# A change to a kernel

A Trainium2 kernel in raw Bass. Each change is traced through the code before it is run; then its result is given, and at the end why.

## The inputs

From the reference program:

~~~python
D_MODEL = 1024
BATCH = 1
SEQ = 512
DEPTH = 1
MEM_LEN = 256
D_MIX = D_MODEL
HEAD_DIM = 64
SG_WIDTH = D_MIX // 2
SG_GROUPS = SG_WIDTH // HEAD_DIM
SG_CHUNK = 128
NSA_WIDTH = D_MIX - SG_WIDTH
NSA_HEADS = NSA_WIDTH // HEAD_DIM
NSA_KV_HEADS = 2
NSA_GROUP = NSA_HEADS // NSA_KV_HEADS
KV_WIDTH = NSA_KV_HEADS * HEAD_DIM
N_BRANCH = 3
CMP_BLOCK = 32
CMP_STRIDE = 16
CMP_HIDDEN = 256
SLC_BLOCK = 64
SLC_TOPK = 16
WINDOW = 512
Q_BLOCK = 128
FORCE_SCORE = 1e4
IN_COLS = 2 * SG_WIDTH + NSA_WIDTH + 6 * KV_WIDTH + NSA_HEADS * N_BRANCH
MEM_HEADS = 4
MEM_HEAD_DIM = 128
D_FF = 4 * D_MODEL
EPS = 1e-6
DEPTH_2 = 2
CTX_LEN = 256
GRID_W = 64
BLOCK = 128
WINDOW_2 = 128
ROPE_BASE = 10000.0
NEG_INF = -1e30
H_A = 8
HKV_A = 2
G_A = H_A // HKV_A
HD_A = 64
SCALE_A = HD_A ** -0.5
H_B = 8
Q_LORA = 384
KV_LORA = 256
NOPE_B = 64
ROPE_B = 32
V_B = 64
SCALE_B = (NOPE_B + ROPE_B) ** -0.5
W_C = 512
CONV_K = 3
W_BRANCH = 512
D_IN = sum(IN_SIZES)
_drawn_inputs = setup_inputs
def setup_inputs(seed=0):
    out = dict(first_inputs(seed))
    for name, value in second_inputs(seed + 1).items():
        if name != "x":
            out[name + "_2"] = value
    return out
def setup_inputs(seed=0):
    import zlib
    import numpy as np
    out = dict(_drawn_inputs(seed))
    spreads = {}
    factors = {'sg_ln_g': 3.626,
     'sg_ln_b': 8.0,
     'q_norm_g': 4.827,
     'k_norm_g': 4.498,
     'cmp_b1': 4.65,
     'cmp_b2': 2.822,
     'norm_mem_g': 8.0,
     'mem_kv_norm_g': 8.0,
     'mem_q_norm_g': 8.0,
     'mem_k_norm_g': 8.0,
     'ctx_2': 3.513,
     'b_mod_2': 5.667,
     'g_post_2': 4.857,
     'sink_2': 8.0,
     'g_qa_2': 8.0,
     'w_qb_2': 3.324,
     'g_kva_2': 8.0}
    for name, (base, spread) in spreads.items():
        noise = np.random.default_rng([zlib.crc32(name.encode()), seed]).standard_normal(out[name].shape)
        drawn = base * np.exp(spread * noise) if base else spread * noise
        out[name] = jnp.asarray(drawn.astype(out[name].dtype))
    for name, factor in factors.items():
        out[name] = (out[name] * factor).astype(out[name].dtype)
    return out
~~~

## The kernel

This version passes the check below. Parts that the changes do not touch are left out, as marked.

~~~python
from contextlib import ExitStack
from dataclasses import dataclass
from typing import Any, Callable
import numpy as np
import concourse.bass as bass
from concourse import mybir
F32 = mybir.dt.float32
F32R = mybir.dt.float32r
BF16 = mybir.dt.bfloat16
ACT = mybir.ActivationFunctionType
ALU = mybir.AluOpType
AX = mybir.AxisListType
# ... lines 13 to 15 left out
NC = 256
NT = NX + NC
# ... lines 18 to 42 left out
    def done(self, name, *key):
        assert (name, *key) not in self.table, (name, key)
        home = HOME.get(name, name)
        self.count[home] = self.count.get(home, 0) + 1
        self.table[(name, *key)] = self.count[home]
        return self.sem(home), 1
# ... lines 49 to 52 left out
    def at(self, name, *key):
        return self.sem(HOME.get(name, name)), self.known[(name, *key)] if self.known else 1
class Ring:
    def __init__(self, n, known):
        self.order, self.free, self.where, self.known = list(range(n)), [()] * (n + 1), {}, known
# ... lines 58 to 62 left out
        before, self.free[i] = self.free[i], freed
# ... lines 64 to 70 left out
class Block:
# ... lines 72 to 81 left out
    def of(self, W):
# ... lines 83 to 86 left out
    rows, at = {}, [0, 0, 0]
# ... lines 88 to 99 left out
def const_arrays():
    p = np.arange(128)
    parts = []
# ... lines 103 to 115 left out
    rb = np.zeros((128, 96))
# ... lines 117 to 146 left out
def weight_blocks(I, C):
# ... lines 148 to 152 left out
    def cut(name, src, part=None, kt=8):
# ... lines 154 to 170 left out
    W = I["w_in"][0]
# ... lines 172 to 203 left out
    at = 12
# ... lines 205 to 217 left out
    for l in range(2):
        W = I["w_in_2"][l]
# ... lines 220 to 222 left out
        for half in range(2):
# ... lines 224 to 256 left out
def drain(steps):
    for _ in steps:
        pass
# ... lines 260 to 266 left out
def build(nc, I, C, out, known):
    ctx = ExitStack()
    with ctx:
        marks = Marks(nc, ctx, known and known["marks"])
        done, landed, at = marks.done, marks.landed, marks.at
        rings = {name: Ring(n, known and known[name]) for name, n in
                 (("ps", 4), ("sa", 4), ("sd", 3), ("rb", 2), ("rs", 4), ("sx", 2))}
        ps, sa, sd, rb, rs, sx = rings.values()
        blocks = weight_blocks(I, C)
        split = [b for b in blocks if b.split]
        of = {}
# ... lines 278 to 285 left out
        def sb(name, *shape, dt=F32, scope=ctx):
            return scope.enter_context(nc.sbuf_tensor(name, list(shape), dt))
        HH, HL = sb("HH", 128, 8, NT, dt=F32R), sb("HL", 128, 8, NT, dt=F32R)
# ... lines 289 to 292 left out
        SA = [sb(f"SA{i}", 128, NT) for i in range(4)]
        SD = [sb(f"SD{i}", 128, NT) for i in range(3)]
        with ExitStack() as sk:
            KVLl = sb("KVLl", 128, 2, NT, dt=F32R, scope=sk)
        RB = [sb(f"RB{i}", 128, NT) for i in range(2)]
        RS, GX = sb("RS", 128, 5, 8), sb("GX", 128, 8)
# ... lines 299 to 362 left out
        with ExitStack() as s2:
            AC, QS = [sb(f"AC{i}", 128, NT, scope=s2) for i in range(2)], sb("QS", 128, 8, scope=s2)
# ... lines 365 to 368 left out
        rows, _ = vec_layout()
# ... lines 370 to 378 left out
        def P(*key):
            return PS[ps[key]]
# ... lines 381 to 391 left out
        TURNS = {0: {"x": (0, NX, 0), "c": (NX, NC, 1)}, 1: {"x": (0, 256, 0), "c": (256, 256, 0)}}
        LATE = (4, 5, 6, 7, 0, 1, 2, 3)
        def beside(late, early):
            early = iter(early)
            for _ in late:
                next(early, None)
            drain(early)
        nts = (NT, NX)
        def unit(qk, span, parts, m, put, ready=(), gate=None, first=True, last=True, rowmask=False,
                 masks=(), sink=None, lies=None, factor=None, late=()):
# ... lines 402 to 432 left out
        def b_units(l, half):
            units = []
            for p in range(2):
                for n in range(nts[l] // 128):
                    for e in range(2):
# ... lines 438 to 442 left out
                        units.append(unit(qk, (128 * c0, 768),
                                          [(c * 128, 128, VB[:, c, i * 64:(i + 1) * 64]) for c in range(c0, 6)], 64, (h // 2, n),
                                          [("qr", l, half, i), ("kbr", l, half, i)],
                                          late=[("vb", l, half, 0), ("vb", l, half, 1)] if (p, n) == (0, 0) else [],
                                          factor=QN[:, n:n + 1]))
            return fresh(units)
        def a_units(l):
            units = []
            for p in range(4):
                for n in range(nts[l] // 128):
                    kvh = p // 2
                    for h in (2 * p, 2 * p + 1):
# ... lines 455 to 460 left out
                        parts = [(128 + 128 * c, 128, V(4 + c)) for c in range(2)]
                        wl = 0
                        if n < 4:
                            b0, b1 = max(0, n - 1), min(4, n + 2)
                            wl = (b1 - b0) * 128
# ... lines 466 to 476 left out
        class Attention:
# ... lines 478 to 495 left out
            def S(self, u):
# ... lines 497 to 516 left out
        class Pairs:
# ... lines 518 to 524 left out
            def S(self, u):
# ... lines 526 to 547 left out
        def tensor_program(pe):
            def slot(key, *freed):
                i, before = ps.take(key if isinstance(key, tuple) else (key,), *freed)
                for m in before:
                    pe.wait_ge(*at(*m))
                return PS[i]
            def whole(b):
                pe.wait_ge(*at("wl", b.s))
                return WH[b.s % NH], WL[b.s % NH]
# ... lines 557 to 559 left out
            def linear(name, x, width, freed, ready=None, parts=None, pace=0, after=None, cut=0, to=None):
                for b in of[name] if parts is None else [of[name][p] for p in parts]:
                    for c in range(0, b.cols, 128):
                        j, m = 2 * b.part + c // 128, min(128, b.cols - c)
                        n = width(j) if callable(width) else width
                        if pace:
                            yield
                        D = slot((to or name, j), *freed(j))
                        if c == 0:
                            wh, wl = whole(b)
                        for k in range(b.kt):
                            if pace and k and k % pace == 0:
                                yield
                            if ready is not None and j == 0:
                                for r in ready(k):
                                    pe.wait_ge(*at(*r))
                            xh, xl = x(k)
                            h, lo = wh[:, k, c:c + m], wl[:, k, c:c + m]
                            d = n if cut and k >= cut else 0
                            first, last = k in (0, cut), k in (b.kt - 1, cut - 1)
                            for o, w in cols_of(n):
                                pe.matmul(D[0:m, d + o:d + o + w], h, xh[:, o:o + w], start=first, stop=False)
                                pe.matmul(D[0:m, d + o:d + o + w], h, xl[:, o:o + w], start=False, stop=False)
                            for o, w in cols_of(n):
                                t = pe.matmul(D[0:m, d + o:d + o + w], lo, xh[:, o:o + w], start=False, stop=last)
                        t.then_inc(*done("lin", to or name, j))
                        if after is not None:
                            after(j)
            def linear_sides(name, tiles, n, freed, ready):
                b = of[name][0]
                Ds, (wh, wl) = {}, whole(b)
                for s, (o, w) in enumerate(cols_of(n)):
                    for j in range(tiles):
# ... lines 593 to 595 left out
                        for k in range(b.kt):
# ... lines 597 to 600 left out
                            xh, xl = HH[:, k, o:o + w], HL[:, k, o:o + w]
# ... lines 602 to 606 left out
            def linear_pair(name, x, n, freed, ready):
                b = of[name][0]
                Ds = [slot((name, j), *freed(j)) for j in range(2)]
                wh, wl = whole(b)
                for k in range(b.kt):
                    for r in ready(k):
                        pe.wait_ge(*at(*r))
                    xh, xl = x(k)
                    for j, D in enumerate(Ds):
                        h, lo = (w[:, k, 128 * j:128 * j + 128] for w in (wh, wl))
                        for o, w in cols_of(n):
                            pe.matmul(D[:, o:o + w], h, xh[:, o:o + w], start=k == 0, stop=False)
                            pe.matmul(D[:, o:o + w], h, xl[:, o:o + w], start=False, stop=False)
                        for o, w in cols_of(n):
                            t = pe.matmul(D[:, o:o + w], lo, xh[:, o:o + w], start=False, stop=k == b.kt - 1)
                        if k == b.kt - 1:
                            t.then_inc(*done("lin", name, j))
            def linear_tok(b, x, ready, ntok, *freed, pace=0):
                D = slot((b.name, b.part), *freed)
                wh, wl = whole(b)
                for i in range(ntok):
                    for k in range(8):
# ... lines 629 to 632 left out
                        xh, xl = (a[:, i * 128:(i + 1) * 128] for a in x(k))
                        to = D[:, i * 256:(i + 1) * 256]
# ... lines 635 to 650 left out
            def add_columns(D, c0, n, src, first, last):
                for c in range(n // 128):
                    t = pe.matmul(D[:, c0 + c:c0 + c + 1], src[:, c * 128:(c + 1) * 128], cm("ones")[:, 0:1],
                                  start=first and c == 0, stop=last,
                                  skip_group_check=True)
                return t
# ... lines 657 to 689 left out
            def soft(A, u):
                un, S = A.units[u], A.S(u)
# ... lines 692 to 702 left out
            def turn(A, u):
                parts, src = A.units[u]["parts"], A.pb(u)
# ... lines 705 to 808 left out
            def mod_step(i):
# ... lines 810 to 814 left out
                W = loaded(b)
# ... lines 816 to 867 left out
            def hidden(kv):
                D = slot(("cmph", kv), ("hpre", kv))
                pe.wait_ge(*at("fb", kv))
                for u in range(2):
                    W = loaded(of[f"cw{kv}"][u])
# ... lines 873 to 876 left out
            def second(kv):
# ... lines 878 to 887 left out
                W = loaded(of[f"cx{kv}"][0])
# ... lines 889 to 951 left out
            drain(linear("wo", hx(NX), NX, lambda j: [("xa", j)],
                         lambda k: [("hl_p", "am", k)] if k < 4 else [low("bt", k - 4)], cut=4,
                         after=lambda j: norm_between("bt", 4, j)))
# ... lines 955 to 959 left out
            drain(linear("mq", hx(NX), NX, lambda j: [("qmr", j)], lambda k: [low("n2", k)], after=norm_of_head))
# ... lines 961 to 970 left out
            drain(linear("mo", lambda k: (oh[:, k, :], ol[:, k, :]), NX, lambda j: [("xm", j)],
# ... lines 972 to 980 left out
            for g in range(4):
                for h in range(4):
                    drain(linear(f"f{g}", hx(NX), NX, lambda j: [("fr", g, j)], (lambda k: [low("n3", k)]) if g == 0 else None, [h],
                                 after=(lambda j: norm_between("n3", 8, j)) if g == 0 else None))
                    mod_next()
                for h in range(4):
                    drain(linear(f"e{g}", lambda k: (FH[:, k, :], FL[:, k, :]), NX, lambda j: [("xf", g, j)],
# ... lines 988 to 990 left out
            for l in range(2):
# ... lines 992 to 997 left out
                def rope(key, *freed):
                    return slot(("rope", l, *key), *freed)
                queries = lambda j: [("qll", l, j)]
                if l == 0:
                    linear_pair("ql0", hx(NT), nt, queries, ready)
                    drain(linear("ql0", hx(NT), nt, queries, parts=[1]))
                    def query_sums(j):
                        if j == 0:
# ... lines 1006 to 1012 stand in the diff
                    next(tile)
                    next(tile)
                    spread_columns("o0c", NC)
                    spread_columns("h1c", NC)
# ... lines 1017 to 1023 stand in the diff
                D = rope(("k",), ("rt", l, "k"))
                pe.wait_ge(*at("kl", l))
                pe.matmul(D[0:96, 0:512], cm("rotB")[0:96, :], KL[0:96, 0:512], start=True, stop=True).then_inc(*done("rot", l, "k"))
                for half in range(2):
                    ps.order = [0, 1, 2, 3]
                    b = of[f"wqb{l}"][half]
                    wh, wl = (b.of(w) for w in whole(b))
                    for i in range(4):
                        D = slot(("qb", l, half, i), ("qbc", l, half, i))
                        for k in range(3):
                            if half + i == 0:
                                pe.wait_ge(*at("qll", l, k))
                            h, lo = wh[:, k, i * 96:(i + 1) * 96], wl[:, k, i * 96:(i + 1) * 96]
# ... lines 1037 to 1044 left out
                    b = of[f"wkvb{l}"][half]
                    wh, wl = (b.of(w) for w in whole(b))
# ... lines 1047 to 1062 left out
                    for g in range(2):
                        D = slot(("vb", l, half, g), ("vb", l, half, g))
                        for i in range(3):
                            to, tok = D[:, i * 256:(i + 1) * 256], slice((3 * g + i) * 128, (3 * g + i + 1) * 128)
# ... lines 1067 to 1072 left out
                def merge(b):
                    drain(linear(f"z{b}{l}", hx(NT), nt, lambda j: [("zm", b, l, j)]))
                    for u in range(4):
                        drain(linear(f"g{b}{l}", hx(NT), nt, lambda j: [("gate", b, l, j)], parts=[u]))
                        drain(linear(f"b{b}{l}", lambda k: (YH[:, k, 0:nt], YL[:, k, 0:nt]), nt, lambda j: [("mm", b, l, j)],
                                     lambda k: [("yl", b, l, k)], [u]))
                merge(1)
                def turn_tile(j):
# ... lines 1081 to 1083 left out
                    pe.matmul(D[:, 0:512], cm("rotA"), SA[sa[src]][:, 0:512], start=True, stop=True).then_inc(*done("rot", l, *key))
# ... lines 1085 to 1090 left out
                ps.order = [0, 1, 2, 3]
                for i, _ in enumerate(linear(f"kq{l}", hx(NT), lambda j: nt if 0 < j < 5 else NT,
# ... lines 1093 to 1097 left out
                drain(linear(f"cc{l}", hx(NT), nt, lambda j: [("cc_", l, j)]))
                drain(linear(f"uc{l}", hx(NT), nt, lambda j: [("uc_", l, j)]))
                drain(linear(f"bc{l}", hx(NT), nt, lambda j: [("bc_", l, j)]))
                merge(2)
                def half(side):
                    o, n, _ = TURNS[l][side]
                    return lambda k: (HH[:, k, o:o + n], HL[:, k, o:o + n])
# ... lines 1105 to 1126 stand in the diff
                    ps.order = [0, 1]
                def turn_out(side, h):
                    for i in (0, 1) if side == "x" else (2, 3):
                        ps.order = [{("x", 0): 3, ("x", 1): 2, ("c", 0): h, ("c", 1): 3 - h}[side, i % 2]]
                        D = slot(("out", h, i), ("out_a" if i % 2 == 0 else "out_d", h, i))
                        for f in range(4):
                            if i % 2 == 0:
                                pe.wait_ge(*at("xt_d" if f == 3 else "xt_p", 1, side, 4 * h + f))
                            t = pe.transpose(D[:, f * 128:(f + 1) * 128], XTc[:, 4 * h + f, i * 128:(i + 1) * 128], cm("ident"))
                        t.then_inc(*done("tr", "out", h, i))
# ... lines 1137 to 1147 stand in the diff
                    elif j == 5:
                        spread_columns("o1x", 256)
# ... lines 1150 to 1160 stand in the diff
                turn_out("c", h)
        def scalar_program(act):
            def taken(ring, bufs, key, *freed):
                i, before = ring.take(key, *freed)
                for m in before:
                    act.wait_ge(*at(*m))
                return bufs[i]
            def split_hi(s):
# ... lines 1169 to 1172 left out
                act.activation(b.of(WH[s % NH]), b.of(WB[b.n % NW]), ACT.Copy).then_inc(*done("wh", s))
            def begin(name, part=0):
                for s in lead[of[name][part].n]:
                    split_hi(s)
            def sq(N, f, src, ready, freed=None, k1=128, last=None):
                n = src.shape[-1]
                if N in ("x", "bt", "mq1") and f == 0:
                    D = RB[rb.pin(N, 2)[0]]
                elif f == 0 and freed is not None:
                    D = taken(rb, RB, N, freed)
# ... lines 1183 to 1187 left out
                act.activation(D[0:k1, 0:n], src, ACT.Square).then_inc(*done("sq", N, f))
            def root(N, n, size, freed=None):
                w = n // 128
                D = RS[:, rs.pin(N, 4)[0], :] if N == "x" else taken(rs, [RS[:, i, :] for i in range(4)], N, ("nbc", N))
                act.wait_ge(*at("nsum", N))
                act.activation(D[:, 0:w], P("norm", N)[:, 0:w], ACT.Sqrt, bias=EP[:, 0:1], scale=1.0 / size).then_inc(*done("nroot", N))
            def root_wide(N, n, size):
                act.wait_ge(*at("nsum", N))
                act.activation(RB[rb[N]][:, 0:n], P("norm", N)[:, 0:n], ACT.Sqrt, bias=EP[:, 0:1], scale=1.0 / size).then_inc(*done("nroot", N))
# ... lines 1197 to 1204 left out
            def to_tok(name, j, m, n):
                D = taken(sa, SA, ("tok", name), ("tr", "tok", name))
                src = name if name == "gt" else {"v": "kv" + name[1:], "va": "kq" + name[2:]}[name.rstrip("01")]
                act.wait_ge(*at("lin", src, j))
# ... lines 1209 to 1214 left out
            def attend(A, after_put=None, fill=()):
                fill = iter(fill)
                for s in range(A.n + 4):
                    u = s - 3
                    if 0 <= u < A.n:
                        parts = A.units[u]["parts"]
# ... lines 1221 to 1249 left out
            def attend_pairs(A, after_put, fill):
                fill = iter(fill)
                for s in range(A.steps + 3):
# ... lines 1253 to 1260 left out
                    if 0 <= s - 2 < A.steps:
                        u = 2 * s - 4
                        parts = A.units[u]["parts"]
# ... lines 1264 to 1469 left out
            def high(g, j):
                act.wait_ge(*at("fsq", g, j))
                if g and j == 0:
                    act.wait_ge(*at("lin", f"e{g - 1}", 7))
                act.activation(FH[:, j, :], SD[sd["f", g, j]][:, 0:512], ACT.Copy).then_inc(*done("fh", g, j))
# ... lines 1475 to 1500 left out
            for l in range(2):
# ... lines 1502 to 1505 left out
                for f in range(8) if l == 0 else ():
                    D = SD[sd["hn", f"h{l}", f]]
# ... lines 1508 to 1518 left out
                    if f == 1:
                        begin(f"ql{l}")
                if l == 0:
# ... lines 1522 to 1529 stand in the diff
                    if j == 2:
                        if l == 1:
                            out_roots("c")
                        begin(f"ql{l}", 1)
                        if l == 1:
                            inputs = next_high("c")
                            for _ in range(4):
                                next(inputs)
                    act.wait_ge(*at("lin", f"ql{l}", j))
                    act.activation(QLh[:, j, 0:nt], P(f"ql{l}", j)[:, 0:nt], ACT.Copy, scale=LS[:, 2, j:j + 1]).then_inc(*done("qlh", l, j))
                    sq(f"qn{l}", j, P(f"ql{l}", j)[:, 0:nt], ("lin", f"ql{l}", j), ("nsum", f"qn{l}"))
# ... lines 1541 to 1546 left out
                for j in range(2):
                    if j % 2:
                        act.wait_ge(*at("lin", f"kvl{l}", j))
                        act.activation(KVL[:, j, :], P(f"kvl{l}", j)[:, 0:NT], ACT.Copy).then_inc(*done("kvr_a", l, j))
                    sq(f"kvn{l}", j, KVL[:, j, :], ("kvr_a" if j % 2 else "kvr_d", l, j), ("nsum", f"kvn{l}"))
                    if j == 0:
                        act.wait_ge(*at("nsum", f"qn{l}"))
# ... lines 1554 to 1557 left out
                act.wait_ge(*at("lin", f"kr{l}", 0))
# ... lines 1559 to 1616 left out
                def q_in(j):
                    D = taken(sa, SA, ("qa", l, j), ("ql", l, 2 * j + 1))
                    act.wait_ge(*at("lin", f"kq{l}", j + 1))
# ... lines 1620 to 1622 left out
                act.wait_ge(*at("lin", f"kq{l}", 0))
# ... lines 1624 to 1649 left out
                for j in range(4):
                    if j % 2 == 0:
                        begin(f"cc{l}", j // 2)
                    act.wait_ge(*at("lin", f"cc{l}", j))
# ... lines 1654 to 1662 left out
                act.wait_ge(*at("ml_p", l, 6))
                act.wait_ge(*at("ml_d", l, 7))
                act.dma_start(XTc[:, :, :], XD[:, :, :]).then_inc(*landed("unspill", l + 1))
                N = f"o{l}"
                act.activation(TL[:, :], EP[:, :], ACT.Sqrt)
                def out_tile(side, i, j):
                    o, n, s_ = TURNS[l][side]
# ... lines 1670 to 1682 stand in the diff
                    n = TURNS[0][side][1]
                    H = f"h1{side}"
                    root(f"o0{side}", n, 1024)
                    D = taken(rs, [RS[:, i, :] for i in range(4)], H, ("nbc", H))
                    act.wait_ge(*at("uv", side, 3))
                    act.activation(D[:, 0:n // 128], D[:, 0:n // 128], ACT.Sqrt, bias=EP[:, 0:1], scale=1.0 / 1024).then_inc(*done("nroot", H))
                def next_high(side):
                    o, n, s_ = TURNS[0][side]
                    H = f"h1{side}"
                    for f in range(8):
                        D, shift = SD[sd["hn", H, f]], MOD[:, 1, f, s_:s_ + 1]
                        if f in LOW_IN_POOL:
                            act.wait_ge(*at("hm", H, f))
                            act.activation(D[:, 0:n], D[:, 0:n], ACT.Identity, bias=shift).then_inc(*done("hb", H, f))
                            act.wait_ge(*at("hb", H, f))
                            act.activation(HH[:, f, o:o + n], D[:, 0:n], ACT.Copy).then_inc(*done("hh", H, f))
                        else:
                            act.wait_ge(*at("hn", H, f))
                            act.activation(HH[:, f, o:o + n], D[:, 0:n], ACT.Identity, bias=shift).then_inc(*done("hh", H, f))
                        if side == "c" and f % 2:
                            act.wait_ge(*at("xt_p", 0, "x", f))
# ... lines 1704 to 1722 stand in the diff
                            yield
                        for h in range(2):
                            yield
                            yield
                            act.wait_ge(*at("tr", "out", h, 0))
                            act.activation(ot[:, 0, h * 512:(h + 1) * 512], P("out", h, 0)[:, 0:512], ACT.Copy).then_inc(*done("out_a", h, 0))
                for j in range(8):
# ... lines 1730 to 1736 stand in the diff
                act.activation(ot[:, 2, h * 512:(h + 1) * 512], P("out", h, 2)[:, 0:512], ACT.Copy).then_inc(*done("out_a", h, 2))
        def vector_program(dve):
            def taken(key, *freed):
                i, before = sd.take(key, *freed)
                for m in before:
                    dve.wait_ge(*at(*m))
                return SD[i]
            def begin(name, part=0):
                for s in lead[of[name][part].n]:
                    split_lo(s)
            def split_lo(s):
                b = split[s]
                dve.wait_ge(*at("wh", s))
                dve.tensor_tensor(b.of(WL[s % NH]), b.of(WB[b.n % NW]), b.of(WH[s % NH]).bitcast(F32), ALU.subtract).then_inc(*done("wl", s))
# ... lines 1751 to 1753 left out
            def inverse_wide(N, n):
                dve.wait_ge(*at("nroot", N))
                dve.reciprocal(RB[rb[N]][:, 0:n], RB[rb[N]][:, 0:n]).then_inc(*done("nrec", N))
# ... lines 1757 to 1793 left out
            def attend(A, fill=()):
                fill = iter(fill)
                for s in range(A.n + 4):
# ... lines 1797 to 1830 left out
                    if 0 <= u < A.n:
                        parts = A.units[u]["parts"]
# ... lines 1833 to 1846 left out
            def attend_pairs(A, fill):
                fill = iter(fill)
                for s in range(A.steps + 3):
# ... lines 1850 to 1869 left out
                    if 0 <= s - 2 < A.steps:
                        u = 2 * s - 3
                        parts = A.units[u]["parts"]
# ... lines 1873 to 1969 left out
            def blocks_of(kv):
                for h in range(2):
                    for e in range(2):
                        src = kcraw[h * 64:h * 64 + 64, kv, :].rearrange("p (n j e) -> p n j e", e=2, j=8)
                        for hh in range(2):
                            to = Fb[e * 64:e * 64 + 64, 8 * hh:8 * hh + 8, h * 31:h * 31 + 31]
# ... lines 1976 to 2193 left out
            for g in range(4):
# ... lines 2195 to 2205 left out
                for j in range(8):
                    if j % 2 == 0:
                        begin(f"e{g}", j // 2)
                    dve.wait_ge(*at("lin", f"e{g}", j))
# ... lines 2210 to 2220 left out
            for l in range(2):
# ... lines 2222 to 2230 left out
                def low_parts(f):
                    for N, o, n, s_ in sides:
                        dve.wait_ge(*at("hh", N, f))
                        dve.scalar_tensor_tensor(HL[:, f, o:o + n], SD[sd["hn", f"h{l}", f]][:, o:o + n], MOD[:, l, f, s_:s_ + 1],
                                                 HH[:, f, o:o + n].bitcast(F32), ALU.add, ALU.subtract).then_inc(*done("hl_d", N, f))
                for f in range(8) if l == 0 else ():
                    dve.wait_ge(*at("xf", 3, 7))
                    D = taken(("hn", f"h{l}", f), ("hl_p", f"h{l}", f) if f in LOW_IN_POOL else ("hl_d", f"h{l}c", f))
# ... lines 2239 to 2241 left out
                    if f and f - 1 not in LOW_IN_POOL:
                        low_parts(f - 1)
# ... lines 2244 to 2251 stand in the diff
                dve.tensor_scalar(LS[:, 2, 0:3], VC[:, r // 128, r % 128:r % 128 + 3], SC_B, None, ALU.mult).then_inc(*done("gqa", l))
                dve.wait_ge(*at("gqa", l))
                for j in range(3):
                    if j == 2:
                        if l == 1:
                            next_sums("c")
                        begin(f"ql{l}", 1)
                        if l == 1:
                            inputs = next_inputs("c")
                            for _ in range(4):
                                next(inputs)
                    dve.wait_ge(*at("sq", f"qn{l}", j))
                    dve.scalar_tensor_tensor(QLl[:, j, 0:nt], P(f"ql{l}", j)[:, 0:nt], LS[:, 2, j:j + 1], QLh[:, j, 0:nt].bitcast(F32),
# ... lines 2265 to 2269 left out
                dve.wait_ge(*at("lin", f"kvl{l}", 0))
# ... lines 2271 to 2293 left out
                def m_low(j):
                    dve.wait_ge(*at("mh", l, j))
                    dve.tensor_tensor(HL[:, j, 0:nt], M[:, j, 0:nt], HH[:, j, 0:nt].bitcast(F32), ALU.subtract).then_inc(*done("ml_d", l, j))
# ... lines 2297 to 2357 left out
                dve.wait_ge(*at("lin", f"b0{l}", 7))
# ... lines 2359 to 2361 left out
                for j in range(4):
# ... lines 2363 to 2365 left out
                    dve.wait_ge(*at("lin", f"uc{l}", j))
# ... lines 2367 to 2379 left out
                for j in range(4):
# ... lines 2381 to 2383 left out
                    dve.wait_ge(*at("lin", f"bc{l}", j))
                    dve.tensor_tensor(Y[:, j, 0:nt], Y[:, j, 0:nt], P(f"bc{l}", j)[:, 0:nt], ALU.mult).then_inc(*done("bc_", l, j))
                merge(2)
                m_low(7)
                N = f"o{l}"
# ... lines 2389 to 2398 stand in the diff
                    o, n, _ = TURNS[0][side]
                    N, H, w, c = f"o0{side}", f"h1{side}", n // 128, o // 128
                    inverse(N, w)
                    E, r, q = P("norm", H), RS[:, rs[N], 0:w], QS[:, c:c + w]
                    dve.wait_ge(*at("nrec", N))
                    dve.wait_ge(*at("nsum", H))
                    dve.tensor_tensor(q, E[:, 0:w], r, ALU.mult).then_inc(*done("uv", side, 0))
                    dve.wait_ge(*at("uv", side, 0))
                    dve.scalar_tensor_tensor(q, E[:, 6:6 + w], 2.0, q, ALU.mult, ALU.add).then_inc(*done("uv", side, 1))
# ... lines 2408 to 2410 left out
                    dve.tensor_tensor(RS[:, rs[H], 0:w], HS[:, c:c + w], q, ALU.add).then_inc(*done("uv", side, 3))
                    inverse(H, w)
                def next_inputs(side):
                    o, n, s_ = TURNS[0][side]
                    N, H = f"o0{side}", f"h1{side}"
                    def normed(f):
                        X = OT[:, f, o:o + n]
                        dve.tensor_tensor(X, X, P("norm", N)[:, 0:n], ALU.mult).then_inc(*done("on", 0, side, f))
                    def low_part(f):
                        dve.wait_ge(*at("hh", H, f))
                        dve.scalar_tensor_tensor(HL[:, f, o:o + n], SD[sd["hn", H, f]][:, 0:n], MOD[:, 1, f, s_:s_ + 1],
                                                 HH[:, f, o:o + n].bitcast(F32), ALU.add, ALU.subtract).then_inc(*done("hl_d", H, f))
                    dve.wait_ge(*at("nbc", N))
                    normed(0)
                    normed(1)
                    for f in range(8):
                        if f < 6:
                            normed(f + 2)
                        if f == 0:
                            dve.wait_ge(*at("nbc", H))
                        dve.wait_ge(*at("xt_p", 0, side, f))
                        D = taken(("hn", H, f), next_low(side, f))
                        dve.scalar_tensor_tensor(D[:, 0:n], XTc[:, f, o:o + n], GM[:, 1, 0, f, s_:s_ + 1], P("norm", H)[:, 0:n], ALU.mult, ALU.mult
                                                 ).then_inc(*done("hm" if f in LOW_IN_POOL else "hn", H, f))
                        if f and f - 1 not in LOW_IN_POOL:
                            low_part(f - 1)
# ... lines 2437 to 2450 stand in the diff
                    X = OT[:, f, o:o + n]
                    dve.tensor_tensor(X, X, P("norm", f"o1{side}")[:, 0:n], ALU.mult).then_inc(*done("on", 1, side, f))
# ... lines 2453 to 2455 left out
                def turned_back(h, i):
                    dve.wait_ge(*at("tr", "out", h, i))
# ... lines 2458 to 2466 stand in the diff
                        dve.wait_ge(*at("nbc", "o1x"))
                        dve.wait_ge(*at("unspill", 2))
                        for f in range(4):
                            last_part("x", f)
                        yield
                        for f in range(4, 8):
                            last_part("x", f)
                        yield
                        for h in range(2):
                            yield
                            yield
                            turned_back(h, 1)
                for j in range(8):
                    if j % 2 == 0 and j < 6:
                        begin(f"o{l}", j // 2)
                    if l == 0:
                        if j == 3:
# ... lines 2484 to 2490 stand in the diff
                last_part("c", f)
            for h in range(2):
                turned_back(h, 3)
        def gpsimd_program(pool):
            def add_sq(N, f, n, k1=128, acc=None):
                acc = (RB[rb[N]] if acc is None else acc)[0:k1, 0:n]
                pool.wait_ge(*at("sq", N, f))
                if f > 1:
                    pool.wait_ge(*at("nadd", N, f - 1))
                pool.tensor_tensor(acc, acc, SA[sa[N, f]][0:k1, 0:n], ALU.add).then_inc(*done("nadd", N, f))
            def low_half(N, f, lo, hi):
                n = lo.shape[-1]
                pool.wait_ge(*at("hh", N, f))
                pool.tensor_tensor(lo, SD[sd["hn", N, f]][:, 0:n], hi.bitcast(F32), ALU.subtract).then_inc(*done("hl_p", N, f))
# ... lines 2505 to 2615 left out
            def next_inputs(side):
                o, n, _ = TURNS[0][side]
                H = f"h1{side}"
                residual(0, side, 0)
                residual(0, side, 1)
                for f in range(8):
                    if f < 6:
                        residual(0, side, f + 2)
                    if f in LOW_IN_POOL:
                        pool.wait_ge(*at("hh", H, f))
                        pool.tensor_tensor(HL[:, f, o:o + n], SD[sd["hn", H, f]][:, 0:n], HH[:, f, o:o + n].bitcast(F32), ALU.subtract
                                           ).then_inc(*done("hl_p", H, f))
                    yield
            for l in range(2):
# ... lines 2630 to 2634 left out
                if l == 1:
                    drain(next_inputs("c"))
# ... lines 2637 to 2648 left out
                def m_low(j):
                    pool.wait_ge(*at("mh", l, j))
                    pool.tensor_tensor(HL[:, j, 0:nt], M[:, j, 0:nt], HH[:, j, 0:nt].bitcast(F32), ALU.subtract).then_inc(*done("ml_p", l, j))
                def merge(b):
                    for j in range(4):
                        pool.wait_ge(*at("yh", b, l, j))
                        pool.tensor_tensor(YL[:, j, 0:nt], SA[sa["z", b, l, j]][:, 0:nt], YH[:, j, 0:nt].bitcast(F32), ALU.subtract
                                           ).then_inc(*done("yl", b, l, j))
                    if b != 1:
                        for j in range(8):
# ... lines 2659 to 2662 left out
                            pool.tensor_tensor(M[:, j, 0:nt], M[:, j, 0:nt], SA[sa["g", b, l, j]][:, 0:nt], ALU.add).then_inc(*done("macc", b, l, j))
                merge(1)
                attend(att[f"a{l}"])
                merge(0)
# ... lines 2667 to 2673 stand in the diff
                            o = TURNS[0][side][0]
                            add_sq(f"oo{side}", i, n, acc=AC[1][:, o:o + n])
                def late_tiles():
                    for i in range(8):
                        tile_sums("c", i)
                        yield
                def early_steps():
                    yield
                    if l == 0:
                        yield from next_inputs("x")
                    else:
                        pool.wait_ge(*at("unspill", 2))
                        for f in (0, 1, 2):
                            residual(1, "x", f)
                        yield
                        for f in (4, 5, 6):
# ... lines 2690 to 2696 stand in the diff
            def load(b):
                for dst, src in b.loads(WB[b.n % NW]):
# ... lines 2699 to 2725 left out
            for b in blocks[1:]:
                if b.n >= NW:
                    before = blocks[b.n - NW]
                    if before.split:
                        sp.wait_ge(*at("wl", before.s))
# ... lines 2731 to 2763 left out
    arrays, I, C = {}, {}, {}
# ... lines 2765 to 2767 left out
        I[name] = nc.dram_tensor(f"in_{name}_dram", a.shape, mybir.dt.from_np(a.dtype), kind="ExternalInput").ap()
# ... lines 2769 to 2779 left out
    arrays, I, C, out = declare(nc, inputs)
# ... lines 2781 to 2783 left out
~~~

## The check

Each version is built for the chip and then run in the instruction-level simulator with its race detector on. The run must end, and the outputs must be finite and agree with the reference within bounds. A version can fail by a data race, a semaphore race, a deadlock, NaN or inf, wrong values, a read of memory that it has not written, or a refusal by the build. The simulator fills memory that was never written with NaN and refuses most reads of bytes that still belong to an earlier tile. The race detector takes semaphore waits and drains, with what follows from them, as order. Queue order serves between TensorE's matmuls and transposes, except in the row-tile case below; on another engine it does not order a compute instruction's write after an earlier compute instruction's read, whatever the distance. It also counts as data races, when nothing orders them, two engines on one PSUM bank and 32-partition quadrant, reads included; two matmuls from different row tiles of one tiling mode into one bank and quadrant; and two Pool instructions in which different Q7 cores both read or both write the same 16 partitions, the cores being counted from each operand's start partition. A wait on an engine's compute instruction covers its earlier compute instructions. Most reads of SBUF or PSUM bytes last written under another tensor's name are refused, padding included.

## Change 1, to the kernel above

~~~diff
--- before.py
+++ after.py
@@ -1006,7 +1006,7 @@
                             sum_columns("qn0", 3, nt, ("qroot", 0))
                     drain(linear("kvl0", hx(NT), NT, lambda j: [("kvr_a" if j % 2 else "kvr_d", 0, j)], after=query_sums))
                 else:
-                    ps.order = [0, 1]
+                    ps.order = [2, 3]
                     linear_pair("ql1", hx(NT), nt, queries, lambda k: [next_low("x", k)])
                     out_sums("c")
                     tile = linear("ql1", hx(NT), nt, queries, parts=[1], pace=4)
@@ -1017,7 +1017,7 @@
                     drain(tile)
                     linear_sides("kvl1", 2, NT, lambda j: [("kvr_a" if j % 2 else "kvr_d", 1, j)],
                                  lambda s, k: [next_low("c", k)] if s else [])
-                    ps.order = [2, 0, 3, 1]
+                    ps.order = [0, 2, 1, 3]
                     sum_columns("qn1", 3, nt, ("qroot", 1))
                 drain(linear(f"kr{l}", hx(NT), NT, lambda j: [("kl", l)]))
                 sum_columns(f"kvn{l}", 2, NT, ("kvn", l, 1))
@@ -1105,22 +1105,16 @@
                 def out_sums(side):
                     o, n, _ = TURNS[0][side]
                     N, H, Q = f"o0{side}", f"h1{side}", f"oo{side}"
-                    ps.order = [2, 3]
+                    ps.order = [2, 3] if side == "x" else [0, 1]
                     D = slot(("norm", N), ("on", 0, side, 7))
-                    pe.wait_ge(*at("nadd", N, 6))
-                    add_columns(D, 0, n, RB[rb[N]], True, False)
+                    pe.wait_ge(*at("nadd", N, 7))
+                    add_columns(D, 0, n, RB[rb[N]], True, True).then_inc(*done("nsum", N))
                     E = slot(("norm", H), ("hn", H, 7))
-                    pe.wait_ge(*at("nadd", Q, 6))
-                    add_columns(E, 0, n, AC[1][:, o:o + n], True, False)
-                    pe.wait_ge(*at("cross", side, 6, "sum"))
-                    add_columns(E, 6, n, AC[0][:, o:o + n], False, False)
-                    pe.wait_ge(*at("sq", N, 7))
-                    add_columns(D, 0, n, SA[sa[N, 7]], False, True).then_inc(*done("nsum", N))
-                    pe.wait_ge(*at("cross", side, 7))
-                    add_columns(E, 6, n, SD[sd["cross", side, 7]], False, True)
-                    pe.wait_ge(*at("sq", Q, 7))
-                    add_columns(E, 0, n, SA[sa[Q, 7]], False, True).then_inc(*done("nsum", H))
-                    ps.order = [0, 1]
+                    pe.wait_ge(*at("cross", side, 7, "sum"))
+                    add_columns(E, 6, n, AC[0][:, o:o + n], True, True)
+                    pe.wait_ge(*at("nadd", Q, 7))
+                    add_columns(E, 0, n, AC[1][:, o:o + n], False, True).then_inc(*done("nsum", H))
+                    ps.order = [0, 1] if side == "x" else [2, 3]
                 def last_sums(side):
                     ps.order = [2]
                     sum_columns_late(f"o1{side}", 8, 256, ("on", 1, side, 7))
@@ -1137,11 +1131,10 @@
                     ps.order = [0, 1]
                 def between(j):
                     if l == 0:
-                        if j == 4:
+                        if j == 5:
                             out_sums("x")
-                        elif j == 5:
+                        elif j == 6:
                             spread_columns("o0x", NX)
-                        elif j == 6:
                             spread_columns("h1x", NX)
                     elif j == 4:
                         last_sums("x")
@@ -1150,11 +1143,24 @@
                     elif j in (1, 3):
                         turn_out("x", j // 2)
                 ps.order = [0, 1]
-                drain(linear(f"o{l}", half("x"), TURNS[l]["x"][1], lambda j: [("ot_a", l, "x", j)],
-                             lambda k: [("ml_d" if k % 2 else "ml_p", l, k)]))
-                freed = lambda j: [("ot_a", l, "c", j)]
-                drain(linear(f"o{l}", half("c"), 256, freed, parts=[2, 3], after=between, to=f"o{l}c"))
-                drain(linear(f"o{l}c", half("c"), 256, freed, after=between))
+                linear_pair(f"o{l}", half("x"), TURNS[l]["x"][1], lambda j: [("ot_a", l, "x", j)],
+                            lambda k: [("ml_d" if k % 2 else "ml_p", l, k)])
+                drain(linear(f"o{l}", half("x"), TURNS[l]["x"][1], lambda j: [("ot_a", l, "x", j)], parts=[1, 2, 3]))
+                for i, j in enumerate(LATE):
+                    b = of[f"o{l}" if i < 4 else f"o{l}c"][j // 2]
+                    if i % 4 == 0:
+                        ps.order = [i // 4]
+                        D = slot(("late", l, i // 4), ("ot_a", l, "c", LATE[i + 3]))
+                    if i % 2 == 0:
+                        wh, wl = whole(b)
+                    to, c = D[:, 256 * (i % 4):256 * (i % 4) + 256], 128 * (j % 2)
+                    for k in range(8):
+                        xh, xl = half("c")(k)
+                        pe.matmul(to, wh[:, k, c:c + 128], xh, start=k == 0, stop=False)
+                        pe.matmul(to, wh[:, k, c:c + 128], xl, start=False, stop=False)
+                        t = pe.matmul(to, wl[:, k, c:c + 128], xh, start=False, stop=k == 7)
+                    t.then_inc(*done("lin", f"o{l}c", j))
+                    between(j)
             last_sums("c")
             spread_columns("o1c", 256)
             for h in range(2):
@@ -1522,8 +1528,6 @@
                     act.wait_ge(*at("spill", 1))
                     act.wait_ge(*at("hl_d", "h0c", 7))
                     act.dma_start(RPb[64:96, :, :], C["crope_b"]).then_inc(*landed("rpb", l))
-                else:
-                    begin("ql1")
                 act.wait_ge(*at("gqa", l))
                 inputs = iter(())
                 for j in range(3):
@@ -1670,13 +1674,13 @@
                     N = f"o{l}{side}"
                     name = f"o{l}" if side == "x" else f"o{l}c"
                     act.wait_ge(*at("lin", name, j))
-                    D = taken(rb, RB, N, ("nsum", N)) if i == 0 else taken(sa, SA, (N, i), ("nsum", N) if i == 7 else ("nadd", N, i))
-                    src = P(name, j)[:, 0:n]
+                    D = taken(rb, RB, N, ("nsum", N)) if i == 0 else taken(sa, SA, (N, i), ("nadd", N, i) if l == 0 or i < 7 else ("nsum", N))
+                    src = P(name, j)[:, 0:n] if side == "x" else P("late", l, i // 4)[:, 256 * (i % 4):256 * (i % 4) + 256]
                     act.activation(D[:, 0:n], src, ACT.Square, scale=0.5).then_inc(*done("sq", N, i))
                     act.activation(OT[:, j, o:o + n], src, ACT.Copy, scale=GM[:, l, 1, j, s_:s_ + 1]).then_inc(*done("ot_a", l, side, j))
                     if l == 0:
                         Q, H = f"oo{side}", f"h1{side}"
-                        D = AC[1][:, o:o + n] if i == 0 else taken(sa, SA, (Q, i), ("nsum", H) if i == 7 else ("nadd", Q, i))[:, 0:n]
+                        D = AC[1][:, o:o + n] if i == 0 else taken(sa, SA, (Q, i), ("nadd", Q, i))[:, 0:n]
                         act.wait_ge(*at("ot_a", 0, side, j))
                         act.activation(D, OT[:, j, o:o + n], ACT.Square).then_inc(*done("sq", Q, i))
                 def out_roots(side):
@@ -1704,19 +1708,25 @@
                             act.wait_ge(*at("xt_p", 0, "c", f))
                             act.dma_start(XD[:, f - 1:f + 1, :], XTc[:, f - 1:f + 1, :]).then_inc(*landed("spill", 2, *([] if f == 7 else [f])))
                         yield
+                def late_weights(i):
+                    if i == 1:
+                        begin(f"o{l}", 3)
+                    elif i % 2 and i < 7:
+                        begin(f"o{l}c", i // 2 - 1)
                 def late_tiles():
                     for i, j in enumerate(LATE):
                         out_tile("c", i, j)
-                        if i == 1:
-                            begin(f"o{l}", 3)
-                        elif i % 2 and i < 7:
-                            begin(f"o{l}c", i // 2 - 1)
+                        if l:
+                            late_weights(i)
                         yield
                 def early_steps():
                     if l == 0:
+                        yield
                         out_roots("x")
-                        yield
-                        yield from next_high("x")
+                        late_weights(1)
+                        for f, _ in enumerate(next_high("x")):
+                            if f in (1, 3):
+                                late_weights(f + 2)
                     else:
                         root("o1x", 256, 1024)
                         for _ in range(3):
@@ -1730,7 +1740,12 @@
                     if j % 2 == 0 and j < 6:
                         begin(f"o{l}", j // 2)
                     out_tile("x", j, j)
-                beside(late_tiles(), early_steps())
+                if l == 0:
+                    drain(early_steps())
+                    begin("ql1")
+                    drain(late_tiles())
+                else:
+                    beside(late_tiles(), early_steps())
             root("o1c", 256, 1024)
             for h in range(2):
                 act.wait_ge(*at("tr", "out", h, 2))
@@ -2244,8 +2259,8 @@
                 def clear_keys():
                     dve.wait_ge(*at("spill", l + 1))
                     dve.memset(KL[:, :], 0.0).then_inc(*done("klz", l))
-                begin(f"ql{l}")
                 if l == 0:
+                    begin("ql0")
                     low_parts(7)
                     clear_keys()
                 r = rows["g_qa"] + 3 * l
@@ -2389,10 +2404,10 @@
                 def cross(side, i, j):
                     o, n, _ = TURNS[0][side]
                     S = AC[0][:, o:o + n]
-                    D = S if i == 0 else taken(("cross", side, i), ("nsum", f"h1{side}") if i == 7 else ("cross", side, i, "sum"))[:, 0:n]
+                    D = S if i == 0 else taken(("cross", side, i), ("cross", side, i, "sum"))[:, 0:n]
                     dve.wait_ge(*at("ot_a", 0, side, j))
                     dve.tensor_tensor(D, XTc[:, j, o:o + n], OT[:, j, o:o + n], ALU.mult).then_inc(*done("cross", side, i))
-                    if 0 < i < 7:
+                    if i:
                         dve.wait_ge(*at("cross", side, i))
                         dve.tensor_tensor(S, S, D, ALU.add).then_inc(*done("cross", side, i, "sum"))
                 def next_sums(side):
@@ -2437,14 +2452,17 @@
                         if f == 7:
                             low_part(7)
                         yield
+                def late_weights(i):
+                    if i == 1:
+                        begin(f"o{l}", 3)
+                    elif i % 2 and i < 7:
+                        begin(f"o{l}c", i // 2 - 1)
                 def late_tiles():
                     for i, j in enumerate(LATE):
                         if l == 0:
                             cross("c", i, j)
-                        if i == 1:
-                            begin(f"o{l}", 3)
-                        elif i % 2 and i < 7:
-                            begin(f"o{l}c", i // 2 - 1)
+                        else:
+                            late_weights(i)
                         yield
                 def last_part(side, f):
                     o, n, _ = TURNS[1][side]
@@ -2458,9 +2476,12 @@
                     dve.tensor_copy(ot[:, i, h * 512:(h + 1) * 512], P("out", h, i)[:, 0:512]).then_inc(*done("out_d", h, i))
                 def early_steps():
                     if l == 0:
+                        yield
                         next_sums("x")
-                        yield
-                        yield from next_inputs("x")
+                        late_weights(1)
+                        for f, _ in enumerate(next_inputs("x")):
+                            if f in (1, 3):
+                                late_weights(f + 2)
                     else:
                         inverse("o1x", 2)
                         yield
@@ -2484,7 +2505,12 @@
                             dve.wait_ge(*at("unspill", l + 1))
                         for f in {3: (0, 1), 4: (2, 3), 5: (4, 5), 6: (6,), 7: (7,)}.get(j, ()):
                             cross("x", f, f)
-                beside(late_tiles(), early_steps())
+                if l == 0:
+                    drain(early_steps())
+                    begin("ql1")
+                    drain(late_tiles())
+                else:
+                    beside(late_tiles(), early_steps())
             inverse("o1c", 2)
             dve.wait_ge(*at("nbc", "o1c"))
             for f in range(8):
@@ -2667,7 +2693,7 @@
                 merge(2)
                 m_low(6)
                 def tile_sums(side, i):
-                    if 0 < i < 7:
+                    if 0 < i < 8 - l:
                         n = TURNS[l][side][1]
                         add_sq(f"o{l}{side}", i, n)
                         if l == 0:
@@ -2690,7 +2716,11 @@
                             residual(1, "x", f)
                 for i in range(8):
                     tile_sums("x", i)
-                beside(late_tiles(), early_steps())
+                if l == 0:
+                    drain(early_steps())
+                    drain(late_tiles())
+                else:
+                    beside(late_tiles(), early_steps())
             for f in (0, 1, 2, 4, 5, 6):
                 residual(1, "c", f)
         def sync_program(sp):
~~~

### Trace

1. Hunks in order.
- H1, H2: layer-1 PSUM ring orders, [0,1]→[2,3] before `ql1`, and [0,2,1,3] before `qn1`.
- H3 `out_sums`: waits move to `nadd N 7`, `cross 7 sum`, `nadd Q 7`. Side c uses slots 0,1. Start flags change.
- H4 `between`: `out_sums("x")` at j=5, both spreads at j=6.
- H5: part 0 of `o{l}` goes through `linear_pair`. The late c tiles are packed four to a slot, `("late", l, 0)` in PS0 and `("late", l, 1)` in PS1, at columns 256·(i%4).
- H6, H10: `begin("ql1")` leaves the head of layer 1.
- H7: ACT `out_tile` reads side c from the late slot; freed marks change.
- H8, H9, H12–H14: for l=0, ACT and DVE drain `early_steps`, then `begin("ql1")`, then `late_tiles`. For l=1 `beside` stays.
- H11: `cross` adds i=7 too.
- H15, H16: Pool `add_sq` runs to i=7 for l=0; drain order changes.

2. Slot width. The passing code writes `D[:, i*256:(i+1)*256]` for i<3 and reads `[:, 0:NT]` with NT=768, so a slot spans more than one bank. PSUM holds 16 KiB per partition, so four slots are at most 4 KiB = 1024 fp32 each. `linear("wo", ..., NX, cut=4)` writes at `d + o` up to 2·512 = 1024, which fixes the width at 1024. Columns 768:1024 are in bounds, and each 256-column output lies inside one bank.

3. Bank map. The Trainium skill, page "PSUM — Partial Sum Buffer", gives a bank as 512 fp32. For a slot starting on a bank boundary, i%4 = 0,1 (columns 0:256, 256:512) share the first bank and i%4 = 2,3 share the second. All writes cover 128 partitions, so every quadrant is involved.

4. Accumulation bits. Tile i=1 begins with `start=k == 0`, which clears the bits of the bank holding tile 0. Tile 0's group has already been issued in full, and matmuls complete in program order; only bits are cleared, the data stays. In `out_sums`, `add_columns(E, 6, ..., True, True)` starts the bank, then columns 0..3 with `start=False` find clear bits and overwrite. The values are right in both places.

5. Does a reader of tile i overlap the writer of tile i+1 in the same bank? PE, l=1, by hand:
- i=0, j=4: slot PS0, `whole` of part 2, 24 matmuls into 0:256, increments `lin o1c 4`. `between(4)` calls `last_sums("x")`.
- i=1, j=5: no `slot`, no `whole` (i odd), 24 matmuls into PS0 256:512 with no wait of their own.
- ACT under `beside`: `out_tile("c", 0, 4)` waits `("lin", "o1c", 4)`, takes RB, then issues Square and Copy on PS0 0:256. It is the first late step, ahead of `root("o1x")`.
So ACT reads PS0's first bank after tile 0 and PE writes that bank in tile 1. On TensorE's side only a wait inside `between(4)` could separate them.

6. `last_sums("x")` sets `ps.order = [2]` and calls `sum_columns_late("o1x", 8, 256, ...)`, whose body is left out. Its arguments name only x-side marks. ACT produces the `sq o1x` marks in the x loop, before `late_tiles`. The slot wait is for PS2's earlier owner, also earlier work. Nothing named there is an ACT mark at or after `ot_a 1 c 4`. In the other direction ACT's wait `lin o1c 4` does not cover tile 1. `taken(rb, ...)` waits for an earlier RB owner: with two slots and `o1x` in one, the other's freed mark predates this stage. The pair is unordered.

7. Later pairs for l=1.
- i=2 (j=6) writes the second bank after `whole` of part 3, whose `wl` follows ACT's `begin(o1, 3)` issued after `out_tile` i=1; a different bank in any case.
- i=3 (j=7) follows `between(6)`, which has no branch for l=1, and has no wait. ACT's `out_tile("c", 2, 6)` waits only `lin o1c 6` and an SA slot, then reads 512:768 while PE writes 768:1024. For this pair every PE line between the two tiles is printed, and none is a wait.
- i=4→5: `between(0)` is empty as well, the same shape in PS1. i=6→7: `between(2)` is empty too.
The same skill page states that different columns of one bank and quadrant still collide, and the check counts it as a race. In the old code each tile had its own slot, guarded by `ot_a`.

8. Same question for l=0. ACT drains `early_steps` first: `out_roots("x")` waits `nsum o0x`, produced at j=5 after tile i=1, so reads of tiles 0,1 follow both writes. `next_high("x")` depends on `nbc h1x` (after i=2). `late_weights(5)` produces the `wh` that tiles 6,7 need. ACT's read of tile 2 waits `lin o0c 6`; is it ordered after tile 3? `begin("ql1")` calls `split_hi`, whose waits are left out and may wait on PE freeing a WH slot, which could cover several late tiles. This is not decided by the printed lines. If uncovered, the race appears already in layer 0: tile 6's read waits `lin o0c 2` only, against tile 7's write.

9. Deadlock in l=0?
- PE i=2 needs `wl` of part 3: ACT `late_weights(1)` follows `out_roots("x")`, which needs `nsum` (j=5, earlier), `uv x 3` from DVE `next_sums`, also earlier. DVE's `late_weights(1)` follows `next_sums("x")`, which needs `nroot` of H, issued in `out_roots`. No cycle.
- Spreads at j=6 need `nrec`, already produced. `nbc` then frees `next_inputs`, whose f=1 and f=3 trips produce the weights for i=4 and i=6.
- Slot PS1 at i=4 waits `ot_a 0 x 7`, done.
- `ql1` takes PS2, PS3, freed by `on 0 x 7` and `hn h1x 7` in the early steps. `out_sums("c")` takes PS0 (freed by `ot_a c 7`) and PS1 (`ot_a c 3`, LATE[7]); both come from the drained late tiles.
- `hn H 7` exists only if 7 is not in `LOW_IN_POOL`; that mark is unchanged by the diff.
- `begin("ql1")` ahead of the late reads could block on a WH slot, but PE's remaining late tiles need no ACT late read. NH is left out, so this cannot be fully closed.

10. New marks. `nadd N 7` and `nadd Q 7`: `0 < i < 8 - l` gives i=7 at l=0. `cross 7 sum`: `if i:` produces it. For l=1, i=7 keeps `nsum N` as its freed mark and Pool stops at 6, which agree. `linear_pair` raises `lin o{l} 0,1`; parts 1..3 raise j=2..7; no duplicate keys.

11. Weighing. Shapes, flags and marks hold, and no cycle shows in the printed lines. The ScalarE read against a TensorE write in one bank and quadrant is unordered on every schedule in layer 1 (tiles 2/3, 4/5, 6/7), and possibly earlier in layer 0. A hang through unseen weight-slot waits is only possible. The forecast is a PSUM bank conflict reported as a data race.

Verdict before the run: it fails with a data race (chance of passing: 12 in 100).

### Result

The version failed with a data race.

~~~text
PsumBankConflict: PSUM bank conflict (core 0): Activation READ(PS0) and the earlier PE WRITE(PS0) both use PSUM bank 0, partitions 0-31, and nothing orders them: the earlier instruction is PE instruction #12312 and engine Activation is only synchronized with PE instructions through #12295.
Prior Instruction I-23639 :  PE Matmult out=[dt.float32@PS0_set+256:[[1024, 128], [1, 256]]] in=[dt.float32r@HH_set+3328:[[6144, 128], [1, 256]], dt.float32r@WH0_set+1152:[[2048, 128], [1, 128]]] start_tensor_calc=False stop_tensor_calc=False tile_size=(128, 128) tile_position=(0, 0) 
Current Instruction I-4833 : ACT Activation wait:S[s_nsum]>=29 out=[dt.float32@RB1_set:[[768, 128], [1, 256]]] in=[dt.float32@PS0_set:[[1024, 128], [1, 256]], 0, 0.5, 0] func=ActivationFunctionType.Square  update:S[s_sq]++1
~~~

## Trying a fix

Step 5's pair, found unordered by step 6: PE #12312 writes PS0+256, which is tile i=1 (HH+3328 = 4·768+256, so l=1), while Activation's Square of tile i=0 into RB1 is ordered only through PE #12295. Each read must await its bank's second tile.

~~~diff
--- before.py
+++ after.py
@@ -1674,5 +1674,5 @@
                     N = f"o{l}{side}"
                     name = f"o{l}" if side == "x" else f"o{l}c"
-                    act.wait_ge(*at("lin", name, j))
+                    act.wait_ge(*at("lin", name, j if side == "x" else LATE[i | 1]))
                     D = taken(rb, RB, N, ("nsum", N)) if i == 0 else taken(sa, SA, (N, i), ("nadd", N, i) if l == 0 or i < 7 else ("nsum", N))
                     src = P(name, j)[:, 0:n] if side == "x" else P("late", l, i // 4)[:, 256 * (i % 4):256 * (i % 4) + 256]
~~~

`LATE[i | 1]` makes tiles 0, 2, 4 and 6 wait for 1, 3, 5 and 7, so both writes of a bank precede its reads, in both layers. The new risk is a cycle: an odd tile takes no weights or slot of its own, and `between` after tiles 0, 2, 4 and 6 needs only x-side work. ACT splits the next weights after tiles 1, 3 and 5, which stays satisfiable. A later hidden fault remains possible. Chance of passing: 86 in 100.

The patched version passed the check.

The run confirms that the wait clears the reported conflict and that no deadlock follows; a version with the wait in layer 1 alone was not run, and the patched version was not run on a chip. It cures the fault, giving up the even tile's read beside the odd tile's matmuls. The forecast's "ACT splits the next weights after tiles 1, 3 and 5" holds in layer 1 for tiles 1 and 3 only, since no block is left to split after tile 5; layer 0 calls `late_weights` in `early_steps`, before its late tiles. The forecast's "must await" is too strong for layer 1: the rule asks for an order either way, so the odd tile's matmuls could wait for the even tile's `ot_a` instead (not run). In layer 0 that wait would close a cycle, because ScalarE needs `nsum`, raised after tile 1, before its late reads.

## Why change 1 failed

The Trainium skill, page "PSUM — Partial Sum Buffer", gives the deciding rule: two engines on one bank and quadrant collide even on disjoint columns, and the check counts that as a race. In the passing kernel a wait for the tile's own `lin` mark sufficed, because each late tile had its own slot, freed by `ot_a`. By that page a chip raises a collision error and readers mostly get wrong data when the accesses overlap (not run on a chip).

The trace in hindsight. Steps 7 and 9 are false where they tie the `wl` of part 3 to `begin(f"o{l}", 3)` in `late_weights(1)`: the x tiles j=6 and j=7 already use part 3 through `parts=[1, 2, 3]`, and ScalarE waits for their `lin` marks before it reaches that call, so part 3 was split earlier and `begin` works ahead of the part it names. For the same reason the claims of steps 8 and 9 that `late_weights(3)` and `late_weights(5)` supply tiles 4 and 6 are likely off by one block; `lead` is left out. None of this changes the bank conflict.

Steps 3, 5 and 6 decided it. Step 6 rested on the left-out body of `sum_columns_late`; the message confirms that it orders nothing here. Step 11 left the reported pair out of its certain list, naming 2/3, 4/5 and 6/7, which the message does not report. The pitch of 1024 from step 2 appears in the message.

Step 8's doubt stays partly open: the failing run reported nothing in layer 0, likely through left-out waits, and the patch adds its wait there too. Steps 7 to 9 rested on the left-out `lead`, `split_hi` and `Ring.take`; the patched version ends in the simulator, so step 9's possible hang did not occur there.

To carry over. When several matmul outputs are packed into one PSUM slot, map each column range to its 512-fp32 bank and check that every ScalarE or VectorE access to a bank and 32-partition quadrant is ordered, before or after, against every matmul that writes there, not only against those of its own tile.
